# A change to a kernel

A Trainium2 kernel in raw Bass. Each change is traced through the code before it is run; then its result is given, and at the end why.

## The inputs

From the reference program:

~~~python
D_MODEL = 1024
BATCH = 1
SEQ = 256
DEPTH = 1
MLA_HEADS = 8
MLA_Q_RANK = 384
MLA_KV_RANK = 256
MLA_NOPE = 64
MLA_ROPE = 32
MLA_V = 64
MLA_SCALE = 1.0 / math.sqrt(MLA_NOPE + MLA_ROPE)
ROPE_THETA = 10000.0
FOX_HEADS = 8
FOX_DIM = 64
FOX_SCALE = 1.0 / math.sqrt(FOX_DIM)
D_FF = 2816
CONV_WIDTH = 3
BLOCK_Q = 128
EPS = 1e-6
N_ADA = 6
IN_SPLITS = (
    MLA_Q_RANK,
    MLA_KV_RANK,
    MLA_ROPE,
    FOX_HEADS * FOX_DIM,
    FOX_HEADS * FOX_DIM,
    FOX_HEADS * FOX_DIM,
    FOX_HEADS,
    D_MODEL,
    D_MODEL,
)
D_IN = sum(IN_SPLITS)
IN_OFFSETS = tuple(int(v) for v in np.cumsum(IN_SPLITS)[:-1])
D_MIX = D_MODEL
D_CONV = D_MIX // 2
D_ATTN = D_MIX - D_CONV
CONV_GROUPS = 8
HEAD_DIM = 64
V_DIM = 2 * HEAD_DIM
N_HEADS = D_ATTN // V_DIM
Q_WIDTH = N_HEADS * 2 * HEAD_DIM
D_IN_2 = 3 * D_CONV + 2 * Q_WIDTH + N_HEADS * V_DIM
Q_BLOCK = 128
N_EXPERT_GROUPS = 4
EXPERTS_PER_GROUP = 8
TOP_K = 2
D_EXPERT = D_MODEL // 2
_drawn_inputs = setup_inputs
def setup_inputs(seed=0):
    out = dict(first_inputs(seed))
    for name, value in second_inputs(seed + 1).items():
        if name != "x":
            out[name + "_2"] = value
    return out
def setup_inputs(seed=0):
    import zlib
    import numpy as np
    out = dict(_drawn_inputs(seed))
    spreads = {}
    factors = {'q_norm_g': 3.365,
     'kv_norm_g': 2.671,
     'conv_b': 3.641,
     'q_norm_g_2': 2.728,
     'k_norm_g_2': 3.502,
     'lambda_k2_2': 3.998,
     'conv_out_g_2': 11.115,
     'attn_subln_g_2': 12.358,
     'ffn_norm_g_2': 5.17}
    for name, (base, spread) in spreads.items():
        noise = np.random.default_rng([zlib.crc32(name.encode()), seed]).standard_normal(out[name].shape)
        drawn = base * np.exp(spread * noise) if base else spread * noise
        out[name] = __import__('jax').numpy.asarray(drawn.astype(out[name].dtype))
    for name, factor in factors.items():
        out[name] = (out[name] * factor).astype(out[name].dtype)
    return out
~~~

## The kernel

This version passes the check below. Parts that the changes do not touch are left out, as marked.

~~~python
import math
from contextlib import ExitStack
import numpy as np
import concourse.bass as bass
from concourse import mybir
F32 = mybir.dt.float32
F32R = mybir.dt.float32r
I32 = mybir.dt.int32
ALU = mybir.AluOpType
ACT = mybir.ActivationFunctionType
AX_X = mybir.AxisListType.X
P = 128
SEQ = 256
TT = SEQ // P
D = 1024
KD = D // P
# ... lines 17 to 19 left out
HEADS = 8
# ... lines 21 to 23 left out
ATT = HEADS * VDIM
# ... lines 25 to 43 left out
ROW = {}
_at = 0
for _name, _n in (("c", 8), ("b_ada", 48), ("mix_g", 8), ("q_g", 3), ("kv_g", 2), ("ffn_g", 8), ("fin_g", 8),
                  ("attn_g2", 8), ("conv_w2", 12), ("conv_out_g2", 4), ("subln", 1), ("ffn_g2", 8),
                  ("qg2", 1), ("kg2", 1), ("lam", 4)):
    ROW[_name] = _at
    _at += _n
assert _at <= P
ROW["conv_w0"], ROW["conv_w1"], ROW["conv_w2_ff"], ROW["conv_b"] = P, P + 2 * FT, 2 * P, 2 * P + 2 * FT
ROWS_TOTAL = 16 * (13 + 3 + 4 + 4)
# ... lines 54 to 59 stand in the diff
    for _ in range(3):
        e = math.floor(math.log2(rest))
        q = 2.0 ** (e - 7)
        parts.append(math.floor(rest / q) * q)
        rest -= parts[-1]
    return parts + [float(np.float32(rest))]
def build(nc, t, out):
    ctx = ExitStack()
    sems = {}
    def S(name):
        if name not in sems:
            sems[name] = ctx.enter_context(nc.semaphore(name))
        return sems[name]
    def sb(name, shape, dt=F32):
        return ctx.enter_context(nc.sbuf_tensor(name, shape, dt))
    with ctx:
        ps = ctx.enter_context(nc.psum_tensor("ps", [P, 8, 512], F32))
# ... lines 77 to 82 left out
        hH = sb("hH", [P, KD, SEQ], F32R)
        hL = sb("hL", [P, KD, SEQ], F32R)
        aH = sb("aH", [P, 12, SEQ], F32R)
        aL = sb("aL", [P, 12, SEQ], F32R)
        xT = sb("xT", [P, KD, SEQ])
# ... lines 88 to 90 left out
        colT = sb("colT", [P, 3 * P])
        adaT = sb("adaT", [P, 6 * KD])
        cact = sb("cact", [P, KD])
        scale_m = sb("scale_m", [P, KD])
        scale_f = sb("scale_f", [P, KD])
        scale_2 = sb("scale_2", [P, KD])
        r12 = sb("r12", [P, TT])
        ident = sb("ident", [P, P])
# ... lines 99 to 107 left out
        bf_b = sb("bf_b", [P, HEADS])
# ... lines 109 to 143 left out
        prob = wc[:, 0:1152].rearrange("p (b n) -> p b n", b=3)
        pT = wc[:, 1152:1920].rearrange("p (b n) -> p b n", b=2)
# ... lines 146 to 159 left out
        kn = flatE[:, 4096:5120].rearrange("p (t n) -> p t n", t=TT)
# ... lines 161 to 185 left out
        hnH = aH[:, 0:8, :].rearrange("p a b -> p (a b)").rearrange("p (t d) -> p t d", t=TT)
        hnL = aL[:, 0:8, :].rearrange("p a b -> p (a b)").rearrange("p (t d) -> p t d", t=TT)
# ... lines 188 to 197 left out
        def rows_of(w, c0, n, k0=0, kn=None):
            v = w.rearrange("(k p) n -> p k n", p=P)
            return v[:, k0:(kn or v.shape[1] - k0) + k0, c0:c0 + n]
        items = []
        def item(name, kn, n, srcs, per_chunk, acc=None):
            chunks = [(k, min(per_chunk, kn - k)) for k in range(0, kn, per_chunk)] if per_chunk else []
            items.append({"name": name, "kn": kn, "n": n, "srcs": srcs, "chunks": chunks, "acc": acc})
        def ada_item(third, i):
            item(f"ada{third}{i}", 2, 2048, [(0, 2048, rows_of(W["w_ada"], 2048 * third, 2048, 2 * i, 2))], 0)
        o = np.cumsum([0, Q_RANK, KV_RANK + ROPE, 512, 512, 520, 512, 512, 512, 512]).tolist()
        win = {nm: (o[i], o[i + 1] - o[i]) for i, nm in enumerate(["cq", "ckv", "fq", "fk", "fv", "g0", "g1", "g2", "g3"])}
        def in_item(nm, acc):
            c0, n = win[nm]
            item(nm, KD, n, [(0, n, rows_of(W["w_in"], c0, n))], 2, acc)
        def half_item(nm, i, w, kn, n, acc):
            item(f"{nm}{i}", kn, n, [(0, n, rows_of(W[w], n * i, n))], 2, acc)
        for i in range(4):
            ada_item(0, i)
# ... lines 216 to 218 left out
        ada_item(1, 0)
        in_item("fk", 2)
        ada_item(1, 1)
        in_item("fv", 0)
        ada_item(1, 2)
        half_item("uq", 0, "w_uq", 3, 384, 2)
        half_item("uq", 1, "w_uq", 3, 384, 0)
        half_item("ukv", 0, "w_ukv", 2, 512, 2)
        ada_item(1, 3)
# ... lines 228 to 237 stand in the diff
            item(f"up{j}", KD, 512, [(0, 256, rows_of(W["w_up"], 256 * j, 256)),
                                     (256, 256, rows_of(W["w_up"], D_FF + 256 * j, 256))], 2, 2 - 2 * (j % 2))
        def wide_item(nm, w, k0, kn):
            item(nm, kn, D, [(0, D, rows_of(W[w], 0, D, k0, kn))], 1)
# ... lines 242 to 250 left out
        for nm, c, acc in (("q2", 3, 0), ("k2", 4, 2), ("v2", 5, 0), ("xc", 0, 2), ("cg", 2, 0), ("bg", 1, 0)):
            item(nm, KD, 512, [(0, 512, rows_of(W["w_in_2"], 512 * c, 512))], 2, acc)
        wide_item("w2o_attn", "w_out_2", 4, 4)
        wide_item("w2o_conv", "w_out_2", 0, 4)
        IT = {}
        n_chunk = n_ada = 0
        loaded = [0] * SLOTS
        for i, it in enumerate(items):
# ... lines 259 to 262 left out
            n_chunk += len(it["chunks"])
            it["c1"] = n_chunk
            n_ada += not it["chunks"]
            it["ada"] = n_ada
            IT[it["name"]] = it
        base_loaded = list(loaded)
        def slot_view(it):
            return slot(it["slot"])[:, 0:it["kn"] * it["n"]].rearrange("p (k n) -> p k n", n=it["n"])
        def raw_chunk(it, ci):
            k0, kn = it["chunks"][ci]
            return slot(it["slot"])[:, k0 * it["n"]:(k0 + kn) * it["n"]], kn * it["n"]
        GATE_STEPS = [a for a in range(2 * HEADS) if a % 4 != 3]
        def split_gate(split, i):
            if i < 12:
                split(f"g{1 + i // 4}", i % 4, i % 4 + 1)
            else:
                split(f"om{(i - 12) // 2}", i % 2, i % 2 + 1)
# ... lines 280 to 285 left out
        def _(sp):
            for i, it in enumerate(items):
                if i >= RING1:
                    before = items[i - RING1]
                    if before["chunks"]:
# ... lines 291 to 295 left out
            def load_pair(e, wait):
                for part, w in enumerate((w_gate, w_upx, w_downx)):
                    if wait is not None:
                        sp.wait_ge(S("expert_used"), wait + part)
                    for j in range(2):
                        s = 2 * part + j
                        kn = 8 if part < 2 else 4
# ... lines 303 to 308 left out
            for s in (0, 1, 2, 4, 5, 3):
                part, j = divmod(s, 2)
                if s < RING1:
                    last = max((it for it in items if it["slot"] == s), key=lambda it: it["c1"])
                    sp.wait_ge(S("chunk_low"), last["c1"])
# ... lines 314 to 374 left out
        def _(act):
# ... lines 376 to 380 left out
            def split(name, a=0, b=None):
                it = IT[name]
                for ci in range(a, len(it["chunks"]) if b is None else b):
                    c = it["c0"] + ci
                    if ci == 0:
                        act.wait_ge(S(f"slot{it['slot']}_loaded"), it["loaded"])
                    if c >= CHUNKS:
                        act.wait_ge(S("chunk_used"), c - CHUNKS + 1)
                    src, n = raw_chunk(it, ci)
                    nc.scalar.activation(wh[:, c % CHUNKS, 0:n], src, ACT.Copy).then_inc(S("chunk_high"), 1)
            def done(name):
                act.wait_ge(S("chunk_used"), IT[name]["c1"])
# ... lines 393 to 423 left out
            def norm_square(n, k, ready):
                act.wait_ge(S("xT_ready"), ready)
# ... lines 426 to 438 left out
            nc.scalar.activation(cact[:], colT[:, ROW["c"]:ROW["c"] + KD], ACT.Silu).then_inc(S("cact"), 1)
# ... lines 440 to 457 left out
            for i in range(2):
                nc.scalar.activation(fqT[:, 2 * i:2 * i + 2, :].rearrange("p a b -> p (a b)"), ps[:, IT["fq"]["acc"] + i, :],
                                     ACT.Copy, scale=FOX_SCALE).then_inc(S("fq_out"), 1)
# ... lines 461 to 463 left out
            for i in range(2):
                nc.scalar.activation(fkT[:, 2 * i:2 * i + 2, :].rearrange("p a b -> p (a b)"), ps[:, IT["fk"]["acc"] + i, :],
                                     ACT.Copy).then_inc(S("fk_out"), 1)
# ... lines 467 to 469 left out
            for j in range(5):
                act.wait_ge(S("lat_turned"), j // 2 + 1)
                g = colT[:, ROW["q_g"] + j:ROW["q_g"] + j + 1]
                nc.scalar.activation(aH[:, j, :], ps[:, 4 + j // 2, 256 * (j % 2):256 * (j % 2) + 256], ACT.Copy, scale=g)\
# ... lines 474 to 480 left out
            def uq_out(i):
                for tt in range(TT):
                    nc.scalar.activation(q_tok[:, tt, 4 * i:4 * i + 4, :].rearrange("p h n -> p (h n)"),
                                         ps[:, IT[f"uq{i}"]["acc"] + tt, 0:384], ACT.Copy).then_inc(S("uq_out"), 1)
            def ukv_out(i):
                for tt in range(TT):
                    kv = ps[:, IT[f"ukv{i}"]["acc"] + tt, :].rearrange("p (h n) -> p h n", h=4)
                    nc.scalar.activation(k_tok[:, tt, 4 * i:4 * i + 4, 0:NOPE], kv[:, :, 0:NOPE], ACT.Copy)\
                        .then_inc(S("ukv_out"), 1)
                    nc.scalar.activation(v_tok[:, tt, 256 * i:256 * i + 256].rearrange("p (h n) -> p h n", h=4),
                                         kv[:, :, NOPE:NOPE + VDIM], ACT.Copy).then_inc(S("ukv_out"), 1)
# ... lines 492 to 501 left out
            def gate_out(j):
# ... lines 503 to 505 left out
                for i in range(2):
                    nc.scalar.activation(sig[:, 4 * j + 2 * i:4 * j + 2 * i + 2, :].rearrange("p a b -> p (a b)"),
                                         ps[:, IT[f"g{j}"]["acc"] + i, :], ACT.Copy).then_inc(S("gate_out"), 1)
            split("g1", 0, 2)
            gate_out(0)
            for i in range(4):
                act.wait_ge(S("k_turned"), i + 1)
                nc.scalar.activation(kT[0:QK, 2 * i:2 * i + 2, :].rearrange("p a b -> p (a b)"), ps[0:QK, 6 + i % 2, :],
                                     ACT.Copy).then_inc(S("kT_out"), 1)
            def exps(a):
                act.wait_ge(S("att_max"), a + 1)
                for tt, (c0, n) in enumerate(((0, P), (P, 2 * P))):
                    v = prob[:, a % 3, c0:c0 + n]
                    nc.scalar.activation(v, v, ACT.Exp, bias=nmax[:, a % 3, tt:tt + 1],
                                         accum_out=rsum[:, a % 3, tt:tt + 1]).then_inc(S("att_exp"), 1)
            def turn_out(a):
                act.wait_ge(S("att_turned"), a + 1)
                if a >= 2:
                    act.wait_ge(S("att_pv"), a - 1)
# ... lines 525 to 531 stand in the diff
            for a in range(N1):
                if a + 1 < N1:
                    exps(a + 1)
                if a in GATE_STEPS:
                    split_gate(split, GATE_STEPS.index(a) + CHUNKS - 1)
                turn_out(a)
                if a in GATE_STEPS and GATE_STEPS.index(a) % 4 == 3:
                    gate_out(1 + GATE_STEPS.index(a) // 4)
                if a >= 2 and a % 2 == 0:
                    o_high(a // 2 - 1)
            split("om1", 1)
            o_high(HEADS - 1)
            for i in range(2):
                split(f"of{i}")
# ... lines 546 to 550 left out
            for m in range(KD):
                act.wait_ge(S("y_ready"), m // 2 + 1)
                nc.scalar.activation(hH[:, m, :], yF[:, m, :], ACT.Copy).then_inc(S("y_high"), 1)
            split("wo1")
            split("up0", 0, 3)
            norm_squares(1)
            split("up0", 3)
            norm_high(1, adaT[:, SH_F:SH_F + KD])
            def conv_first(j):
# ... lines 560 to 562 left out
                for m in range(4):
                    tile = 2 * j + m if m < 2 else FT + 2 * j + m - 2
                    nc.scalar.activation(conv[:, j % 2, m, :], ps[:, IT[f"up{j}"]["acc"] + m // 2, 256 * (m % 2):256 * (m % 2) + 256],
                                         ACT.Identity, scale=colT[:, ROW["conv_w2_ff"] + tile:ROW["conv_w2_ff"] + tile + 1],
                                         bias=colT[:, ROW["conv_b"] + tile:ROW["conv_b"] + tile + 1]).then_inc(S("conv_1"), 1)
# ... lines 568 to 571 left out
            def ff_high(j):
                act.wait_ge(S("act_f"), j + 1)
                if j >= UP_A:
                    act.wait_ge(S("chunk_used"), IT["dn2"]["c1"])
                k = 2 * j if j < UP_A else 2 * (j - UP_A)
                nc.scalar.activation(aH[:, k:k + 2, :], actF[:, j % 2], ACT.Copy).then_inc(S("ff_high"), 1)
# ... lines 578 to 598 left out
            for k in range(KD):
                norm_square(2, k, XT_BASE[2] + k + 1)
                nc.scalar.activation(n_t[:, k, :], xT[:, k, :], ACT.Square,
                                     scale=colT[:, ROW["fin_g"] + k:ROW["fin_g"] + k + 1]).then_inc(S("norm_sq"), 1)
# ... lines 603 to 616 left out
            for tt in range(TT):
                nc.scalar.activation(v2[:, tt, :], ps[:, IT["v2"]["acc"] + tt, :], ACT.Copy).then_inc(S("v2_out"), 1)
# ... lines 619 to 622 left out
            for i in range(2):
                nc.scalar.activation(cz[:, 2 * i:2 * i + 2, :].rearrange("p a b -> p (a b)"), ps[:, IT["xc"]["acc"] + i, :],
                                     ACT.Copy).then_inc(S("xc_out"), 1)
            for i in range(2):
                act.wait_ge(S("k2_turned"), i + 1)
                nc.scalar.activation(kT2[:, 2 * i:2 * i + 2, :].rearrange("p a b -> p (a b)"), ps[:, 6 + i, :], ACT.Copy,
                                     scale=colT[:, ROW["kg2"]:ROW["kg2"] + 1]).then_inc(S("kT2_out"), 1)
            N2 = 2 * N_HEADS2
            def turn_out2(h):
# ... lines 632 to 634 left out
                nc.scalar.activation(pT[:, h % 2, :], ps[:, 4 + h % 2, 0:3 * P], ACT.Copy).then_inc(S("diff_pT"), 1)
            w2c = ROW["conv_w2"]
            exps(N1)
            for st in range(N2):
# ... lines 639 to 646 left out
                if st == 4:
                    act.wait_ge(S("cg_out"), 2)
                    for m in range(4):
                        nc.scalar.activation(cy[:, m, :], cz[:, m, :], ACT.Copy, scale=colT[:, w2c + 8 + m:w2c + 9 + m])\
# ... lines 651 to 656 left out
            for i in range(2):
                act.wait_ge(S("o2_turned"), i + 1)
                nc.scalar.activation(aH[:, 4 + 2 * i:6 + 2 * i, :].rearrange("p a b -> p (a b)"), ps[:, 4 + i, :], ACT.Copy,
# ... lines 660 to 662 left out
            nc.scalar.activation(aH[:, 0:4, :], mixF, ACT.Copy).then_inc(S("mix_high"), 1)
            split("w2o_conv", 2)
            norm_squares(4)
            for i in range(4):
                act.wait_ge(S("hn_turned"), i + 1)
                nc.scalar.activation(hnH[:, i // 2, 512 * (i % 2):512 * (i % 2) + 512], ps[:, 4 + i % 2, :], ACT.Copy)\
                    .then_inc(S("hn_high"), 1)
            for i in range(4):
                act.wait_ge(S("res_turned"), i + 1)
                nc.scalar.activation(y_acc[:, i // 2, 512 * (i % 2):512 * (i % 2) + 512], ps[:, i, :], ACT.Copy)\
# ... lines 673 to 677 left out
            def gather_out(first, count):
                for i in range(4):
                    act.wait_ge(S("gathered"), count + i)
                    nc.scalar.activation(xg[:, 2 * i:2 * i + 2, :].rearrange("p a b -> p (a b)"), ps[:, 6 + i % 2, :], ACT.Copy)\
                        .then_inc(S("xg_out"), 1)
            act.wait_ge(S("npass_ready"), 1)
            n = act.value_load(npass[0:1, 0:1], min_val=1, max_val=SEQ // CAP)
            with act.Fori(0, n) as p:
                gather_out(True, p * (4 * TURNS + 4) + 1)
                with act.Fori(0, TURNS) as g:
                    turn = p * TURNS + g
                    act.wait_ge(S("put_turned"), turn + 1)
                    nc.scalar.activation(putT.rearrange("p a b -> p (a b)"), ps[:, 5, :], ACT.Copy).then_inc(S("putT_out"), 1)
                    for r in range(2):
# ... lines 692 to 696 left out
                        nc.scalar.activation(eactT.rearrange("p a b -> p (a b)"), ps[:, 2, :], ACT.Copy).then_inc(S("e_actT"), 1)
                        act.wait_ge(S("expert_used"), turn * 6 + 3 * r + 3)
                        nc.scalar.activation(eout, ps[:, 3:5, :].rearrange("p a b -> p (a b)"), ACT.Copy)\
                            .then_inc(S("e_out"), 1)
        @block.tensor
# ... lines 702 to 708 stand in the diff
                main = n if n > 520 else min(n, 512)
                k0, kn = it["chunks"][ci]
                c = it["c0"] + ci
# ... lines 712 to 717 stand in the diff
                    if by_token:
                        for tt in range(TT):
                            ts = slice(tt * P, tt * P + P)
                            o_ = ps[:, b0 + tt, 0:main]
                            mm(o_, xh[:, k, ts], h[:, 0:main], st, False)
                            mm(o_, xl[:, k, ts], h[:, 0:main], False, False)
                            ins = mm(o_, xh[:, k, ts], l[:, 0:main], False, sp_)
                            if n > main:
                                o_ = ps[:, 4, tt * (n - main):(tt + 1) * (n - main)]
                                mm(o_, xh[:, k, ts], h[:, main:n], st and tt == 0, False)
                                mm(o_, xl[:, k, ts], h[:, main:n], False, False)
                                ins = mm(o_, xh[:, k, ts], l[:, main:n], False, sp_)
                    else:
                        for m in range(n // P):
                            cs = slice(m * P, m * P + P)
                            o_ = ps[:, b0 + m // 2, 256 * (m % 2):256 * (m % 2) + 256]
                            mm(o_, h[:, cs], xh[:, k, :], st and m % 2 == 0, False)
                            mm(o_, h[:, cs], xl[:, k, :], False, False)
# ... lines 736 to 745 stand in the diff
                w = slot_view(it)
                for kk in range(2):
                    k = 2 * i + kk
                    for q in range(4):
                        ins = mm(ps[32 * q:32 * q + 1, 7, :], cact[:, k:k + 1], w[:, kk, 512 * q:512 * q + 512],
                                 k == 0, k == KD - 1)
                ins.then_inc(S("ada_used"), 1)
            def ada_turn(third):
                pe.wait_ge(S("ada_row"), third + 1)
                for s in range(4):
                    ins = nc.tensor.transpose(ps[:, 6, s * P:s * P + P], ada_rows[third][:, s * P:s * P + P], ident[:])
                ins.then_inc(S("ada_turned"), 1)
            def norm_sums(n, bank):
                for k in range(KD):
                    pe.wait_ge(S("norm_sq"), SQ_BASE[n] + (2 * k + 1 if n == 2 else k + 1))
                    ins = mm(ps[:, bank, 0:SEQ], ones, n_sq[:, k, :], k == 0, k == KD - 1)
                    if n == 2:
                        pe.wait_ge(S("norm_sq"), SQ_BASE[n] + 2 * k + 2)
                        ins = mm(ps[:, bank, SEQ:2 * SEQ], ones, n_t[:, k, :], False, k == KD - 1)
                ins.then_inc(S("norm_sum"), 1)
            def norm_spread(ready, count, src, bank, c0=0):
                pe.wait_ge(S(ready), count)
                for tt in range(TT):
                    ins = mm(ps[:, bank, c0 + tt * P:c0 + tt * P + P], src[:, tt:tt + 1].to_broadcast([P, P]), ident[:],
# ... lines 770 to 773 left out
            for i in range(3):
                ins = nc.tensor.transpose(ps[:, 0, i * P:i * P + P], rows[:, i, :], ident[:])
            ins.then_inc(S("rows_turned"), 1)
            pe.wait_ge(S("x_loaded"), 16)
            for i in range(4):
                for kk in range(2):
                    for tt in range(TT):
                        k = 2 * i + kk
                        ins = nc.tensor.transpose(ps[:, 1 + i, 256 * kk + P * tt:256 * kk + P * tt + P],
                                                  x_tok[:, tt, k * P:k * P + P], ident[:])
# ... lines 784 to 788 left out
            for i in range(4):
                ada_part(0, i)
            ada_turn(0)
            linear("cq", hH, hL, True, ready=("norm_in", [IN_BASE[0] + k + 1 for k in range(KD)]))
# ... lines 793 to 796 left out
            ada_part(1, 0)
# ... lines 798 to 805 left out
            for j in range(5):
                for tt in range(TT):
                    src = cqkv[:, tt, j * P:j * P + P]
                    ins = nc.tensor.transpose(ps[:, 4 + j // 2, 256 * (j % 2) + P * tt:256 * (j % 2) + P * tt + P], src, ident[:])
# ... lines 810 to 820 left out
            linear("uq0", aH, aL, True)
            pe.wait_ge(S("fv_out"), 2)
            linear("uq1", aH, aL, True)
            pe.wait_ge(S("uq_out"), 2)
            linear("ukv0", aH[:, 3:5], aL[:, 3:5], True)
            ada_part(1, 3)
            pe.wait_ge(S("uq_out"), 4)
            linear("ukv1", aH[:, 3:5], aL[:, 3:5], True)
            pe.wait_ge(S("ukv_out"), 4)
            pe.wait_ge(S("f_out"), 2)
            for ci in range(4):
                if ci == 1:
                    ada_turn(1)
                chunk("g0", ci, hH, hL, False)
            pe.wait_ge(S("rope_done"), 1)
            for i in range(4):
                for src, bank, sem, free in ((q_tok, 4, "q_turned", "qT_out"), (k_tok, 6, "k_turned", "kT_out")):
                    if i >= 2:
                        pe.wait_ge(S(free), i - 1)
                    elif bank == 6 and i == 0:
                        pe.wait_ge(S("ada_cols"), 2)
                    for hh in range(2):
                        for tt in range(TT):
                            c0 = 256 * hh + P * tt
                            ins = nc.tensor.transpose(ps[0:QK, bank + i % 2, c0:c0 + P], src[:, tt, 2 * i + hh, :], ident[:])
                    ins.then_inc(S(sem), 1)
            def scores(a):
                if a >= 2:
                    pe.wait_ge(S("att_in"), a - 1)
                h = a % HEADS
                for tt, (c0, n) in enumerate(((0, P), (P, 2 * P))):
                    o_ = ps[:, 2 + a % 2, c0:c0 + n]
                    qs = slice(tt * P, tt * P + P)
                    if a < HEADS:
                        r = slice(64 * (h % 2), 64 * (h % 2) + 64)
                        mm(o_, fqT[r, h // 2, qs], fkT[r, h // 2, 0:n], tt == 0, False)
                        ins = mm(o_, ident[0:HEADS, h:h + 1].to_broadcast([HEADS, P]), nFT[:, 0:n], False, True)
                    else:
                        ins = mm(o_, qT[0:QK, h, qs], kT[0:QK, h, 0:n], tt == 0, True)
                ins.then_inc(S("att_logits"), 1)
            def turn(a):
                pe.wait_ge(S("att_p"), a + 1)
                if a >= 2:
                    pe.wait_ge(S("att_pT"), a - 1)
                for i, c0 in enumerate((0, P, 2 * P)):
                    ins = nc.tensor.transpose(ps[:, 4 + a % 2, i * P:i * P + P], prob[:, a % 3, c0:c0 + P], ident[:])
                ins.then_inc(S("att_turned"), 1)
            def values(a):
                pe.wait_ge(S("att_pT"), a + 1)
                j = a // 2
                if a % 2 == 0 and j >= 2:
                    pe.wait_ge(S("o_low"), j - 1)
# ... lines 873 to 880 stand in the diff
            pe.wait_ge(S("qT_out"), 4)
            pe.wait_ge(S("kT_out"), 4)
            pe.wait_ge(S("ukv_out"), 8)
            scores(0)
            scores(1)
            for a in range(N1):
                if a + 2 < N1:
                    scores(a + 2)
                if a in GATE_STEPS:
                    i = GATE_STEPS.index(a)
                    if i and i % 4 == 0:
                        pe.wait_ge(S("gate_out"), 2 * (i // 4) + 2)
                    chunk(f"g{1 + i // 4}", i % 4, hH, hL, False)
# ... lines 894 to 916 stand in the diff
            norm_spread("norm_rstd", 2, rstd, 5)
            for j in range(UP_A):
                if j >= 2:
                    pe.wait_ge(S("act_f"), j - 1)
                linear(f"up{j}", hH, hL, False, ready=("norm_in", [IN_BASE[1] + k + 1 for k in range(KD)]) if j == 0 else None)
            for i in range(3):
                pe.wait_ge(S("ff_low"), 2 * i + 2)
                linear(f"dn{i}", aH[:, 4 * i:4 * i + 4], aL[:, 4 * i:4 * i + 4], False, 4, i == 0, False)
# ... lines 925 to 927 left out
            for i in range(3, 6):
                pe.wait_ge(S("ff_low"), min(2 * i + 2, 11))
                k = 4 * (i - 3)
                linear(f"dn{i}", aH[:, k:k + 4], aL[:, k:k + 4], False, 4, False, i == 5)
# ... lines 932 to 934 left out
            norm_spread("norm_r12", 1, r12, 3, SEQ)
            linear("q2", hH, hL, True, ready=("norm_in", [IN_BASE[3] + k + 1 for k in range(KD)]))
# ... lines 937 to 945 left out
            for src, bank, ready, sem in ((qn, 4, "qn", "q2_turned"), (kn, 6, "kn", "k2_turned")):
                pe.wait_ge(S(ready), 1)
                for i in range(2):
                    for hh in range(2):
                        for tt in range(TT):
                            h = 2 * i + hh
                            ins = nc.tensor.transpose(ps[:, bank + i, 256 * hh + P * tt:256 * hh + P * tt + P],
                                                      src[:, tt, h * P:h * P + P], ident[:])
                    ins.then_inc(S(sem), 1)
            def scores2(a):
# ... lines 956 to 959 left out
                for tt, (c0, n) in enumerate(((0, P), (P, 2 * P))):
                    ins = mm(ps[:, 2 + a % 2, c0:c0 + n], qT2[r, h, tt * P:tt * P + P], kT2[r, h, 0:n], tt == 0, True)
                ins.then_inc(S("att_logits"), 1)
            def turn2(h):
# ... lines 964 to 966 left out
                for i, c0 in enumerate((0, P, 2 * P)):
                    ins = nc.tensor.transpose(ps[:, 4 + h % 2, i * P:i * P + P], prob[:, (N1 + 2 * h) % 3, c0:c0 + P], ident[:])
                ins.then_inc(S("diff_turned"), 1)
            def values2(h):
# ... lines 971 to 976 left out
                mm(ps[:, 6 + h % 2, P:2 * P], pT[:, h % 2, 2 * P:3 * P], v2[:, 1, vs], False, True).then_inc(S("diff_pv"), 1)
# ... lines 978 to 1127 left out
        def _(dve):
# ... lines 1129 to 1134 left out
            def split(name, a=0, b=None):
                it = IT[name]
                for ci in range(a, len(it["chunks"]) if b is None else b):
                    c = it["c0"] + ci
                    dve.wait_ge(S("chunk_high"), c + 1)
                    src, n = raw_chunk(it, ci)
                    V.tensor_tensor(wl[:, c % CHUNKS, 0:n], src, wh[:, c % CHUNKS, 0:n].bitcast(F32), ALU.subtract)\
                        .then_inc(S("chunk_low"), 1)
            def done(name):
                dve.wait_ge(S("chunk_used"), IT[name]["c1"])
            def mean_sq(dst, src, width, sem):
                V.tensor_scalar(dst, src, 1.0 / width, EPS, ALU.mult, ALU.add).then_inc(S(sem), 1)
            def norm_mean(bank):
                link(V.tensor_tensor(n_diag, ps[:, bank, 0:SEQ].rearrange("p (t n) -> p t n", t=TT),
                                     ident[:].unsqueeze(1).to_broadcast([P, TT, P]), ALU.mult))
                link(V.tensor_reduce(ssq[:, 0:TT], n_diag, AX_X, ALU.add))
                mean_sq(ms[:, 0:TT], ssq[:, 0:TT], D, "norm_ms")
            def norm_apply(n, bc, scale, shift, beside=None):
                def low(k):
                    dve.wait_ge(S("norm_high"), IN_BASE[n] + k + 1)
                    if shift is None:
                        ins = V.tensor_tensor(hL[:, k, :], n_t[:, k, :], hH[:, k, :].bitcast(F32), ALU.subtract)
                    else:
                        ins = V.scalar_tensor_tensor(out=hL[:, k, :], in0=n_t[:, k, :], scalar=shift[:, k:k + 1],
                                                     in1=hH[:, k, :].bitcast(F32), op0=ALU.add, op1=ALU.subtract)
# ... lines 1160 to 1175 left out
            V.tensor_copy(colT[:], ps[:, 0, 0:3 * P]).then_inc(S("cols"), 1)
# ... lines 1177 to 1188 left out
            link(V.tensor_scalar(trig[:, 1], trig[:, 1], magic, None, ALU.add))
            link(V.tensor_scalar(trig[:, 1], trig[:, 1], magic, None, ALU.subtract))
            cur = trig[:, 0]
            for part in two_pi_parts():
                link(V.scalar_tensor_tensor(out=trig[:, 2], in0=trig[:, 1], scalar=-part, in1=cur, op0=ALU.mult, op1=ALU.add))
# ... lines 1194 to 1196 left out
            link(V.tensor_tensor(scale_2[:], colT[:, ROW["fin_g"]:ROW["fin_g"] + KD], colT[:, ROW["attn_g2"]:ROW["attn_g2"] + KD],
                                 ALU.mult))
            dve.wait_ge(S("norm_sum"), 1)
            norm_mean(4)
            dve.wait_ge(S("rope_sin"), 2)
# ... lines 1202 to 1215 stand in the diff
                .then_inc(S("ada_cols"), 1)
            dve.wait_ge(S("ada_cols"), 1)
            dve.wait_ge(S("norm_bc"), 1)
            norm_apply(0, ps[:, 5, 0:SEQ], scale_m, adaT[:, SH_M:SH_M + KD], "cq")
            split("ckv")
            done("cq")
            for tt in range(TT):
                V.tensor_copy(cqkv[:, tt, 0:Q_RANK], ps[:, IT["cq"]["acc"] + tt, 0:Q_RANK]).then_inc(S("lat_copied"), 1)
            split("fq", 0, 2)
            done("ckv")
            for tt in range(TT):
                V.tensor_copy(cqkv[:, tt, Q_RANK:CKQ], ps[:, IT["ckv"]["acc"] + tt, 0:CKQ - Q_RANK]).then_inc(S("lat_copied"), 1)
            split("fq", 2)
            dve.wait_ge(S("lat_sq"), 4)
            link(V.tensor_scalar(ms[:, 0:2], ssq[:, 0:2], 1.0 / Q_RANK, EPS, ALU.mult, ALU.add))
# ... lines 1231 to 1233 left out
            for j, (c0, n) in enumerate(((0, Q_RANK), (Q_RANK, KV_RANK))):
# ... lines 1235 to 1242 left out
            link(V.tensor_tensor(fz[:, 0], ps[:, 4, 0:TT * HEADS].rearrange("p (t h) -> p t h", t=TT),
                                 bf_b[:].unsqueeze(1).to_broadcast([P, TT, HEADS]), ALU.add))
# ... lines 1245 to 1247 left out
            for tt in range(TT):
                V.tensor_copy(fv_tok[:, tt, :], ps[:, IT["fv"]["acc"] + tt, :]).then_inc(S("fv_out"), 1)
            for j in range(5):
                dve.wait_ge(S("lat_high"), min(2 * (j // 2) + 2, 5))
                g = colT[:, ROW["q_g"] + j:ROW["q_g"] + j + 1]
                V.scalar_tensor_tensor(out=aL[:, j, :], in0=ps[:, 4 + j // 2, 256 * (j % 2):256 * (j % 2) + 256], scalar=g,
                                       in1=aH[:, j, :].bitcast(F32), op0=ALU.mult, op1=ALU.subtract).then_inc(S("lat_low"), 1)
            dve.wait_ge(S("fz_ln"), 1)
            V.tensor_tensor(fz[:, 2], fz[:, 0], fz[:, 1], ALU.subtract).then_inc(S("logf"), 1)
            dve.wait_ge(S("f_cum"), 2)
            V.tensor_copy(f_tok[:].rearrange("p t h -> p (t h)"), ps[:, 6, 256:256 + TT * HEADS]).then_inc(S("f_out"), 1)
            V.tensor_scalar(nFT[:], ps[0:HEADS, 5, 0:256], -1.0, None, ALU.mult).then_inc(S("f_out"), 1)
            split("uq1")
# ... lines 1261 to 1266 stand in the diff
            def rope(x1, x2, cos_b, sin_b, tmp_a, tmp_b, last_sem):
                V.tensor_tensor(tmp_a, x2, sin_b, ALU.mult)
                link(V.tensor_tensor(tmp_b, x1, sin_b, ALU.mult))
                V.tensor_tensor(x1, x1, cos_b, ALU.mult)
                link(V.tensor_tensor(x2, x2, cos_b, ALU.mult))
                V.tensor_tensor(x1, x1, tmp_a, ALU.subtract)
                ins = V.tensor_tensor(x2, x2, tmp_b, ALU.add)
# ... lines 1274 to 1282 left out
            for tt in range(TT):
                V.tensor_copy(k_tok[:, tt, :, NOPE:QK], cqkv[:, tt, r0:r0 + ROPE].unsqueeze(1).to_broadcast([P, HEADS, ROPE]))
            dve.wait_ge(S("uq_out"), 4)
            ta = wc[:, 1408:1664].rearrange("p (t h n) -> p t h n", t=TT, h=HEADS)
            tb = wc[:, 1664:1920].rearrange("p (t h n) -> p t h n", t=TT, h=HEADS)
            cos_b = cos_t.unsqueeze(2).to_broadcast([P, TT, HEADS, HALF])
            sin_b = sin_t.unsqueeze(2).to_broadcast([P, TT, HEADS, HALF])
# ... lines 1290 to 1295 left out
            def logits_in(a):
# ... lines 1297 to 1300 left out
                if 3 <= a < 2 * HEADS + 3:
                    dve.wait_ge(S("att_turned"), min(a - 2, 2 * HEADS))
                if a >= 2 * HEADS + 3:
                    dve.wait_ge(S("diff_turned"), (a - 3 - 2 * HEADS) // 2 + 1)
                bank = 2 + a % 2
                src = ps[:, bank, 0:3 * P]
                if a < HEADS:
                    for tt, (c0, n) in enumerate(((0, P), (P, 2 * P))):
                        ins = V.scalar_tensor_tensor(out=prob[:, b, c0:c0 + n], in0=src[:, c0:c0 + n],
                                                     scalar=f_tok[:, tt, a:a + 1], in1=mask[:, c0:c0 + n],
                                                     op0=ALU.add, op1=ALU.add)
                elif a < 2 * HEADS:
                    ins = V.scalar_tensor_tensor(out=prob[:, b, :], in0=src, scalar=MLA_SCALE, in1=mask[:],
                                                 op0=ALU.mult, op1=ALU.add)
                else:
                    ins = V.tensor_tensor(prob[:, b, :], src, mask[:], ALU.add)
                ins.then_inc(S("att_in"), 1)
                dve.wait_ge(S("att_in"), a + 1)
                V.tensor_reduce(nmax[:, b, 0:1], prob[:, b, 0:P], AX_X, ALU.max, negate=True)
                V.tensor_reduce(nmax[:, b, 1:2], prob[:, b, P:3 * P], AX_X, ALU.max, negate=True).then_inc(S("att_max"), 1)
            def norm_p(a):
                b = a % 3
                dve.wait_ge(S("att_exp"), 2 * a + 2)
                link(V.reciprocal(rinv[:, b, :], rsum[:, b, :]))
                V.tensor_scalar(prob[:, b, 0:P], prob[:, b, 0:P], rinv[:, b, 0:1], None, ALU.mult)
                V.tensor_scalar(prob[:, b, P:3 * P], prob[:, b, P:3 * P], rinv[:, b, 1:2], None, ALU.mult)\
# ... lines 1327 to 1333 stand in the diff
            logits_in(0)
            for a in range(N1):
                if a + 1 < N1:
                    logits_in(a + 1)
                if a in GATE_STEPS:
                    split_gate(split, GATE_STEPS.index(a) + CHUNKS - 1)
                norm_p(a)
                if a >= 3 and a % 2 == 1:
# ... lines 1342 to 1347 stand in the diff
                    m = 4 * i + 2 * j
                    dve.wait_ge(S("sig_ready"), i + 1 + (2 if name == "of" else 0))
                    src = ps[:, IT[f"{name}{i}"]["acc"] + j, :].rearrange("p (a b) -> p a b", a=2)
                    if name == "om":
                        V.tensor_tensor(yF[:, m:m + 2, :], sig[:, m:m + 2, :], src, ALU.mult).then_inc(S("om_out"), 1)
                    else:
                        link(V.tensor_tensor(sig[:, 8 + m:10 + m, :], sig[:, 8 + m:10 + m, :], src, ALU.mult))
                        V.tensor_tensor(yF[:, m:m + 2, :], yF[:, m:m + 2, :], sig[:, 8 + m:10 + m, :], ALU.add)\
# ... lines 1356 to 1361 stand in the diff
            split("wo0")
            for i in range(2):
                o_proj("of", i)
# ... lines 1365 to 1374 stand in the diff
                    .then_inc(S(sem), 1)
            for i in range(2):
                done(f"wo{i}")
                for j in range(4):
                    residual(4 * i + j, ps[:, IT[f"wo{i}"]["acc"] + j // 2, 256 * (j % 2):256 * (j % 2) + 256],
# ... lines 1380 to 1388 stand in the diff
            def conv_rest(j):
                dve.wait_ge(S("conv_1"), 4 * j + 4)
                for tap, row in ((1, "conv_w1"), (2, "conv_w0")):
                    for m in range(4):
                        tile = 2 * j + m if m < 2 else FT + 2 * j + m - 2
                        src = ps[:, IT[f"up{j}"]["acc"] + m // 2, 256 * (m % 2):256 * (m % 2) + 256 - tap]
                        v = conv[:, j % 2, m, tap:SEQ]
                        ins = V.scalar_tensor_tensor(out=v, in0=src, scalar=colT[:, ROW[row] + tile:ROW[row] + tile + 1], in1=v,
                                                     op0=ALU.mult, op1=ALU.add)
# ... lines 1398 to 1405 left out
            def ff_low(j):
                dve.wait_ge(S("ff_high"), j + 1)
                k = 2 * j if j < UP_A else 2 * (j - UP_A)
                V.tensor_tensor(aL[:, k:k + 2, :], actF[:, j % 2], aH[:, k:k + 2, :].bitcast(F32), ALU.subtract)\
# ... lines 1410 to 1432 left out
            for m in range(KD):
                residual(m, ps[:, 4 + m // 2, 256 * (m % 2):256 * (m % 2) + 256], adaT[:, G_F + m:G_F + m + 1], "xT_ready")
# ... lines 1435 to 1437 left out
            link(V.tensor_tensor(n_diag, ps[:, 2, SEQ:2 * SEQ].rearrange("p (t n) -> p t n", t=TT),
                                 ident[:].unsqueeze(1).to_broadcast([P, TT, P]), ALU.mult))
            link(V.tensor_reduce(ssq[:, TT:2 * TT], n_diag, AX_X, ALU.add))
# ... lines 1441 to 1448 left out
            for k in range(KD):
                V.scalar_tensor_tensor(out=xT[:, k, :], in0=xT[:, k, :], scalar=colT[:, ROW["fin_g"] + k:ROW["fin_g"] + k + 1],
                                       in1=ps[:, 3, 0:SEQ], op0=ALU.mult, op1=ALU.mult).then_inc(S("xT_ready"), 1)
# ... lines 1452 to 1456 left out
            def tok_out(name, dst):
                done(name)
                for tt in range(TT):
                    V.tensor_copy(dst[:, tt, :], ps[:, IT[name]["acc"] + tt, :]).then_inc(S(f"{name}_out"), 1)
# ... lines 1461 to 1567 left out
            V.tensor_tensor(aL[:, 0:4, :], mixF, aH[:, 0:4, :].bitcast(F32), ALU.subtract).then_inc(S("mix_low"), 1)
# ... lines 1569 to 1578 left out
            for k in range(KD):
                V.scalar_tensor_tensor(out=n_sq[:, k, :], in0=xT[:, k, :], scalar=colT[:, ROW["ffn_g2"] + k:ROW["ffn_g2"] + k + 1],
                                       in1=ps[:, 5, 0:SEQ], op0=ALU.mult, op1=ALU.mult).then_inc(S("norm_in"), 1)
# ... lines 1582 to 1653 left out
            with dve.Fori(0, n) as p:
                with dve.Fori(0, TURNS) as g:
                    turn = p * TURNS + g
                    gidx = p * (TURNS + 1) + g
                    for r in range(2):
# ... lines 1659 to 1667 left out
                        for i in range(4):
# ... lines 1669 to 1672 left out
                            V.tensor_tensor(v, v, ps[:, 6 + i % 2, :], ALU.add).then_inc(S("y_sum"), 1)
                dve.wait_ge(S("gathered"), p * (4 * (TURNS + 1)) + 4 * (TURNS + 1))
                dve.wait_ge(S("put_half"), p * (2 * (TURNS + 1)) + 2 * (TURNS + 1))
                V.tensor_scalar(slot_no[:], slot_no[:], float(CAP), None, ALU.add).then_inc(S("slot_next"), 1)
# ... lines 1677 to 1703 left out
~~~

## The check

Each version is built for the chip and then run in the instruction-level simulator with its race detector on. The run must end, and the outputs must be finite and agree with the reference within bounds. A version can fail by a data race, a semaphore race, a deadlock, NaN or inf, wrong values, a read of memory that it has not written, or a refusal by the build. The simulator fills memory that was never written with NaN and refuses most reads of bytes that still belong to an earlier tile.

## Change 1, to the kernel above

~~~diff
--- before.py
+++ after.py
@@ -54,6 +54,7 @@
 XT_BASE = {0: 0, 1: 4, 2: 4 + KD, 4: 4 + 3 * KD}
 SQ_BASE = {0: 0, 1: KD, 2: 2 * KD, 4: 4 * KD}
 IN_BASE = {0: 0, 1: KD, 3: 2 * KD, 4: 3 * KD}
+ADA_AFTER_GATE = {1: (0,), 2: (1, 2), 3: (3,)}
 SH_M, SC_M, G_M, SH_F, SC_F, G_F = (i * KD for i in range(6))
 def two_pi_parts():
     parts, rest = [], 2 * math.pi
@@ -228,10 +229,11 @@
         half_item("ukv", 1, "w_ukv", 2, 512, 0)
         for i, acc in enumerate((2, 0, 0, 0)):
             in_item(f"g{i}", acc)
-        for i, (nm, w) in enumerate((("om", "w_o_mla"), ("of", "w_o_fox"))):
+            for j in ADA_AFTER_GATE.get(i, ()):
+                ada_item(2, j)
+        for nm, w in (("om", "w_o_mla"), ("of", "w_o_fox")):
             for j in range(2):
                 half_item(nm, j, w, 4, 512, 2 - 2 * j)
-                ada_item(2, 2 * i + j)
         for j in range(2):
             half_item("wo", j, "w_out", KD, 512, 2 - 2 * j)
         def up_item(j):
@@ -525,7 +527,9 @@
                 nc.scalar.activation(pT[:, a % 2, :], ps[:, 4 + a % 2, 0:3 * P], ACT.Copy).then_inc(S("att_pT"), 1)
             def o_high(j):
                 act.wait_ge(S("att_pv"), 2 * j + 2)
-                nc.scalar.activation(aH[:, (j + 4) % 8, :], ps[:, 6 + j % 2, 0:SEQ], ACT.Copy).then_inc(S("o_high"), 1)
+                if j:
+                    act.wait_ge(S("o_low"), j)
+                nc.scalar.activation(aH[:, (j + 4) % 8, :], ps[:, 6, 256 * (j % 2):256 * (j % 2) + SEQ], ACT.Copy).then_inc(S("o_high"), 1)
             N1 = 2 * HEADS
             split("g1", 2, 3)
             exps(0)
@@ -702,7 +706,7 @@
         def _(pe):
             def mm(o_, l, r, start, stop):
                 return nc.tensor.matmul(o_, l, r, start=start, stop=stop, skip_group_check=True)
-            def chunk(name, ci, xh, xl, by_token, banks=None, first=True, last=True):
+            def chunk(name, ci, xh, xl, by_token, banks=None, first=True, last=True, ready=None):
                 it = IT[name]
                 n = it["n"]
                 b0 = it["acc"] if banks is None else banks
@@ -712,6 +716,8 @@
                 pe.wait_ge(S("chunk_low"), c + 1)
                 for kk in range(kn):
                     k = k0 + kk
+                    if ready is not None:
+                        pe.wait_ge(S(ready[0]), ready[1][k])
                     st, sp_ = first and k == 0, last and k == it["kn"] - 1
                     h = wh[:, c % CHUNKS, kk * n:(kk + 1) * n]
                     l = wl[:, c % CHUNKS, kk * n:(kk + 1) * n]
@@ -736,10 +742,8 @@
                             ins = mm(o_, l[:, cs], xh[:, k, :], False, sp_)
                 ins.then_inc(S("chunk_used"), 1)
             def linear(name, xh, xl, by_token, banks=None, first=True, last=True, ready=None):
-                for ci, (k0, kn) in enumerate(IT[name]["chunks"]):
-                    if ready is not None:
-                        pe.wait_ge(S(ready[0]), ready[1][k0 + kn - 1])
-                    chunk(name, ci, xh, xl, by_token, banks, first, last)
+                for ci in range(len(IT[name]["chunks"])):
+                    chunk(name, ci, xh, xl, by_token, banks, first, last, ready)
             def ada_part(third, i):
                 it = IT[f"ada{third}{i}"]
                 pe.wait_ge(S(f"slot{it['slot']}_loaded"), it["loaded"])
@@ -873,8 +877,9 @@
                 h = a % HEADS
                 v = fv_tok if a < HEADS else v_tok
                 r = slice(64 * (a % 2), 64 * (a % 2) + 64)
-                mm(ps[r, 6 + j % 2, 0:SEQ], v[:, 0, 64 * h:64 * h + 64], pT[:, a % 2, 0:SEQ], True, False)
-                mm(ps[r, 6 + j % 2, P:SEQ], v[:, 1, 64 * h:64 * h + 64], pT[:, a % 2, SEQ:SEQ + P], False, True)\
+                c0 = 256 * (j % 2)
+                mm(ps[r, 6, c0:c0 + SEQ], v[:, 0, 64 * h:64 * h + 64], pT[:, a % 2, 0:SEQ], True, False)
+                mm(ps[r, 6, c0 + P:c0 + SEQ], v[:, 1, 64 * h:64 * h + 64], pT[:, a % 2, SEQ:SEQ + P], False, True)\
                     .then_inc(S("att_pv"), 1)
             N1 = 2 * HEADS
             pe.wait_ge(S("gate_out"), 2)
@@ -894,23 +899,22 @@
                 turn(a)
                 if a >= 1:
                     values(a - 1)
+                if a in GATE_STEPS and GATE_STEPS.index(a) % 4 == 3:
+                    for j in ADA_AFTER_GATE[1 + GATE_STEPS.index(a) // 4]:
+                        ada_part(2, j)
             values(N1 - 1)
             pe.wait_ge(S("o_low"), HEADS)
             linear("om0", aH, aL, False)
-            ada_part(2, 0)
+            ada_turn(2)
             pe.wait_ge(S("gate_out"), 8)
             linear("om1", aH, aL, False)
-            ada_part(2, 1)
             pe.wait_ge(S("om_out"), 2)
             linear("of0", aH[:, 4:8], aL[:, 4:8], False)
-            ada_part(2, 2)
             pe.wait_ge(S("om_out"), 4)
             linear("of1", aH[:, 4:8], aL[:, 4:8], False)
-            ada_part(2, 3)
             y_low = ("y_low", [1] * 4 + [2] * 4)
             pe.wait_ge(S("y_ready"), 2)
             linear("wo0", hH, hL, False, ready=y_low)
-            ada_turn(2)
             pe.wait_ge(S("y_ready"), 4)
             linear("wo1", hH, hL, False)
             norm_sums(1, 4)
@@ -1202,14 +1206,16 @@
             link(V.tensor_tensor(trig[:, 1], trig[:, 4], trig[:, 4], ALU.mult))
             V.tensor_scalar(trig[:, 4], trig[:, 1], -2.0, 1.0, ALU.mult, ALU.add).then_inc(S("trig"), 1)
             sin_t, cos_t = trig[:, 3], trig[:, 4]
-            def ada_out(third):
+            def ada_row_out(third):
                 dve.wait_ge(S("ada_used"), 4 * third + 4)
                 V.tensor_copy(ada_rows[third], ps[:, 7, :]).then_inc(S("ada_row"), 1)
+            def ada_out(third):
                 dve.wait_ge(S("ada_turned"), third + 1)
                 src = ps[:, 6, :].rearrange("p (s q r) -> p q s r", s=4, q=4)[:, :, :, 0]
                 dst = adaT[:, 16 * third:16 * third + 16].rearrange("p (q s) -> p q s", q=4)
                 b = colT[:, ROW["b_ada"] + 16 * third:ROW["b_ada"] + 16 * third + 16].rearrange("p (q s) -> p q s", q=4)
                 link(V.tensor_tensor(dst, src, b, ALU.add))
+            ada_row_out(0)
             ada_out(0)
             V.scalar_tensor_tensor(out=scale_m[:], in0=adaT[:, SC_M:SC_M + KD], scalar=1.0,
                                    in1=colT[:, ROW["mix_g"]:ROW["mix_g"] + KD], op0=ALU.add, op1=ALU.mult)\
@@ -1261,6 +1267,7 @@
             split("ukv0")
             split("ukv1")
             split("g0", 0, 2)
+            ada_row_out(1)
             ada_out(1)
             V.tensor_copy(lam[:, 4:5], adaT[:, 0:1]).then_inc(S("ada_cols"), 1)
             split("g0", 2)
@@ -1327,7 +1334,7 @@
                     .then_inc(S("att_p"), 1)
             def o_low(j):
                 dve.wait_ge(S("o_high"), j + 1)
-                V.tensor_tensor(aL[:, (j + 4) % 8, :], ps[:, 6 + j % 2, 0:SEQ], aH[:, (j + 4) % 8, :].bitcast(F32),
+                V.tensor_tensor(aL[:, (j + 4) % 8, :], ps[:, 6, 256 * (j % 2):256 * (j % 2) + SEQ], aH[:, (j + 4) % 8, :].bitcast(F32),
                                 ALU.subtract).then_inc(S("o_low"), 1)
             N1 = 2 * HEADS
             split("g1", 2, 3)
@@ -1342,6 +1349,8 @@
                     o_low((a - 3) // 2)
             split("om1", 1)
             o_low(HEADS - 1)
+            dve.wait_ge(S("att_turned"), 2 * HEADS)
+            ada_row_out(2)
             def o_proj(name, i):
                 done(f"{name}{i}")
                 for j in range(2):
@@ -1356,6 +1365,10 @@
                             .then_inc(S("y_ready"), 1)
             split("of0")
             o_proj("om", 0)
+            ada_out(2)
+            V.scalar_tensor_tensor(out=scale_f[:], in0=adaT[:, SC_F:SC_F + KD], scalar=1.0,
+                                   in1=colT[:, ROW["ffn_g"]:ROW["ffn_g"] + KD], op0=ALU.add, op1=ALU.mult)\
+                .then_inc(S("ada_cols"), 1)
             split("of1")
             o_proj("om", 1)
             dve.wait_ge(S("om_out"), 4)
@@ -1365,10 +1378,6 @@
                 dve.wait_ge(S("y_high"), 4 * i + 4)
                 V.tensor_tensor(hL[:, 4 * i:4 * i + 4, :], yF[:, 4 * i:4 * i + 4, :], hH[:, 4 * i:4 * i + 4, :].bitcast(F32),
                                 ALU.subtract).then_inc(S("y_low"), 1)
-            ada_out(2)
-            V.scalar_tensor_tensor(out=scale_f[:], in0=adaT[:, SC_F:SC_F + KD], scalar=1.0,
-                                   in1=colT[:, ROW["ffn_g"]:ROW["ffn_g"] + KD], op0=ALU.add, op1=ALU.mult)\
-                .then_inc(S("ada_cols"), 1)
             split("wo1")
             def residual(m, src, scale, sem):
                 V.scalar_tensor_tensor(out=xT[:, m, :], in0=src, scalar=scale, in1=xT[:, m, :], op0=ALU.mult, op1=ALU.add)\
@@ -1380,9 +1389,9 @@
                              adaT[:, G_M + 4 * i + j:G_M + 4 * i + j + 1], "xT_ready")
                 if i == 0:
                     split("up0", 0, 3)
-            split("up0", 3)
             dve.wait_ge(S("norm_sum"), 2)
             norm_mean(4)
+            split("up0", 3)
             dve.wait_ge(S("ada_cols"), 3)
             dve.wait_ge(S("norm_bc"), 2)
             norm_apply(1, ps[:, 5, 0:SEQ], scale_f, adaT[:, SH_F:SH_F + KD])
~~~

### Trace

1. Hunks in order.
- `ADA_AFTER_GATE`: new table, {1:(0), 2:(1,2), 3:(3)}.
- Items: `ada2*` move from between the `om`/`of` items to behind g1, g2 and g3.
- ACT `o_high`: new wait `o_low >= j`; the source becomes bank 6, columns 256*(j%2), in place of bank 6+j%2.
- PE `chunk`/`linear`: the `ready` wait moves from once a chunk to once a k.
- PE `values`: output goes to bank 6 halves.
- PE loop: `ada_part(2, j)` runs inside the attention loop (bank 7); `ada_turn(2)` (bank 6) follows om0.
- DVE: `ada_out` is split into `ada_row_out` and `ada_out`; third 2 gets its row copy after `o_low(7)` behind an `att_turned >= 16` wait, and its output after `o_proj("om", 0)`.
- DVE `o_low`: reads a half of bank 6.
- DVE: `split("up0", 3)` moves behind `norm_mean(4)`.

2. Items against use. GATE_STEPS is 0,1,2,4,5,6,8,9,10,12,13,14. Index%4 == 3 falls at indices 3, 7, 11, which are a = 4, 9, 14, giving `ADA_AFTER_GATE[1]`, `[2]`, `[3]`. PE then consumes g1, ada20, g2, ada21, ada22, g3, ada23, om0, which is the item order. Each third has four parts, so `ada_used` reaches 12, and `ada_row_out(2)` waits for 4*2+4 = 12. The ring refill lines are partly left out; since use order equals load order, no printed cycle appears.

3. Does the new ACT wait close a cycle? `o_high(j)` stands at ACT a = 2j+2 and needs `o_low(j-1)`, which stands at DVE a = 2j+1 after `norm_p(2j+1)`. That needs exps(2j+1), issued on ACT at a = 2j. First: o_high(1) at a=4 needs o_low(0) at DVE a=3, exps(3) at ACT a=2. Last: o_high(7) after the loop needs o_low(6) at DVE a=15, exps(15) at ACT a=14. All needed ACT work precedes the wait, so there is no cycle here.

4. `ready` per k. For `y_low` the list is [1]*4+[2]*4, and k runs 0..7; for `norm_in` the values are IN_BASE+k+1. Each k waits before its own matmuls, so its hH/hL slice is still covered. `y_low` 2 comes after `y_high` 8, independent of PE's wo0. Closed.

5. Accumulation in the shared bank. `values(a)` issues a start=True matmul and at once the second into the same half. The Trainium skill's PSUM page says a first matmul clears written-bits, not data, for the whole bank in its quadrants. For a=2 this clears bits of half 0 on partitions 0–63, but the half-0 pair of a=0 has already been issued in order and closed. Data in half 0 stays. No partial sum is lost, so wrong values do not follow.

6. Is bank 6 held by one engine at a time? The unchanged guard in `values` is `if a % 2 == 0 and j >= 2: pe.wait_ge(S("o_low"), j - 1)`. It was sized for two buffers: j=2 waits for o_low(0), j=3 for o_low(1). For j=1 (a=2) there is no `o_low` wait at all. Formerly j=1 used bank 7 while bank 6 was being read; now both are bank 6.

7. Does another wait order a=2 behind the readers of j=0? `values(2)` waits for `att_pT >= 3`, raised by `turn_out(2)`. ACT at a=2 runs `turn_out(2)` and only then `o_high(0)`, so that semaphore precedes the read. On PE, `values(2)` follows `turn(3)`, which waits for `att_p >= 4`, raised by DVE's `norm_p(3)`. DVE at a=3 runs `norm_p(3)` and only then `o_low(0)`. `norm_p(3)` needs `att_exp >= 8` from exps(3), issued on ACT at a=2 before `o_high(0)`. The other PE work in the a=3 trip, `scores(5)`, waits for `att_in >= 4`, from logits_in(3), earlier still. Step 3 is no gate for PE either. Nothing puts `o_high(0)` or `o_low(0)` before `values(2)`.

8. Overlap in numbers. `o_low(0)` reads ps[:, 6, 0:256], all four quadrants. `values(2)` writes ps[0:64, 6, 256:512], quadrants 0 and 1. The columns are disjoint, but bank × quadrant is shared. The PSUM page counts a TensorE write against a VectorE or ScalarE read in one bank × quadrant as a collision even on disjoint columns, with wrong data returned. After `norm_p(3)` DVE goes straight to `o_low(0)` while PE needs only three transposes before `values(2)`, if `att_pT` is ready; the two are close in time.

9. Middle trip: a=8, j=4 waits for `o_low >= 3`, i.e. o_low(2), while o_low(3) reads half 1 of the same bank. Last even trip: a=14, j=7 waits for `o_low >= 6`, i.e. o_low(5), while o_low(6) at DVE a=15 is still free. The same gap stands on each pair. The new wait in `o_high` orders ACT against DVE only, leaving PE unguarded.

10. Remaining places. `ada_part(2, ·)` writes bank 7 rows; attention no longer touches bank 7, and PE passed `kT_out >= 4` before `scores(0)`, so the k-turn readers of that bank are done. `ada_row_out(2)` waits for `ada_used` 12, so its bank 7 read follows the writes. `ada_turn(2)` waits for `ada_row >= 3`, and PE had `o_low >= 8` before om0, so bank 6 is free. `ada_out(2)` waits for `ada_turned >= 3`; PE issues that right after om0, needing only DVE work placed earlier. The backing bytes of `ada_rows[2]` are defined in lines left out. `scale_f` is written earlier than before and read after `ada_cols >= 3`.

11. `norm_mean(4)` ahead of `split("up0", 3)`: it needs `norm_sum` 2, from PE after wo1 and ACT `norm_squares(1)`, which stands before ACT's `split("up0", 3)`. DVE had already split wo1 and up0 0–2. No cycle.

12. Weighing: values, counts and the moved ada work hold on the printed lines. The unguarded fact is PE writing one half of bank 6 while ACT or DVE reads the other, unordered from a=2 onward. A detector that counts bank conflicts should meet it in the first attention trips. The forecast is a data race in the form of a PSUM bank conflict.

Verdict before the run: it fails with a data race (chance of passing: 12 in 100).

### Result

The version failed with a data race.

~~~text
PsumBankConflict: PSUM bank conflict (core 0): PE WRITE(ps) and the earlier Activation READ(ps) both use PSUM bank 6, partitions 0-31, and nothing orders them: the earlier instruction is Activation instruction #129 and engine PE is only synchronized with Activation instructions through #128.
Prior Instruction I-569 : ACT Activation wait:S[att_pv]>=2 out=[dt.float32r@aH_set+1024:[[3072, 128], [1, 256]]] in=[dt.float32@ps_set+3072:[[4096, 128], [1, 256]], 0, 1, 0] func=ActivationFunctionType.Copy  update:S[o_high]++1
Current Instruction I-2262 :  PE Matmult wait:S[att_pT]>=3 out=[dt.float32@ps_set+3328:[[4096, 64], [1, 256]]] in=[dt.float32@wc_set+1152:[[1920, 128], [1, 256]], dt.float32@wa_set+2176:[[3072, 128], [1, 64]]] start_tensor_calc=True stop_tensor_calc=False tile_size=(128, 64) tile_position=(0, 0) 
~~~

## Trying a fix

Steps 6 to 8 found it. I-569, reading ps+3072, is `o_high(0)`; I-2262, writing ps+3328, is the first matmul of `values(2)`. Both use bank 6, and `att_pT` 3 precedes that read. Each new pair must wait for `o_low` to reach j, from j = 1.

~~~diff
--- before.py
+++ after.py
@@ -873,6 +873,6 @@
                 pe.wait_ge(S("att_pT"), a + 1)
                 j = a // 2
-                if a % 2 == 0 and j >= 2:
-                    pe.wait_ge(S("o_low"), j - 1)
+                if a % 2 == 0 and j >= 1:
+                    pe.wait_ge(S("o_low"), j)
                 h = a % HEADS
                 v = fv_tok if a < HEADS else v_tok
~~~

`o_low(j-1)` follows `o_high(j-1)`, so one wait covers both readers. The new risk is a cycle: `values(2j)` in PE trip 2j+1 needs DVE's `o_low(j-1)` in trip 2j+1, whose inputs are `norm_p(2j+1)`, ACT's trip 2j and `values(2j-1)`, all issued earlier. The last pair needs 7, reached at DVE a=15. A fault hidden in the moved `ada2` work or in left-out lines stays possible, but the printed counts fit. Chance of passing: 88 in 100.

The patched version passed the check.

The run confirms that `o_low` >= j, asked before each pair from j = 1, orders the bank 6 reads before the next pair's writes, and that the wait closes no cycle; the patched version was not run on a chip. It cures the fault with no more order than one shared bank needs. It gives up the overlap of `values(2j)` with `o_high(j-1)` and `o_low(j-1)`. The `ada2` move stays.

## Why change 1 failed

The rule is the Trainium skill's, on its PSUM page: a TensorE write and a ScalarE or VectorE read in one bank and quadrant collide even on disjoint columns. Before the change, neighbouring values of j used banks 6 and 7. A bank was reused only at distance two, which the guard `j >= 2` with `o_low` >= j - 1 covered. A chip is harmed whenever the two overlap in time; not run.

The trace in hindsight. No step needs correcting on what the runs show. Step 7 decided the case, by showing that the waits in front of `values(2)` are all met without `o_high(0)` or `o_low(0)`. Step 8 dwelt on `o_low(0)`, while the message names the ScalarE read, which step 7 also covers. The message says nothing of the later pairs in step 9; the patched guard orders them too. Step 10 left the bytes of `ada_rows[2]` open on omitted lines; the patched version keeps that work and passed.

To carry over. When two buffers that alternated between PSUM banks are packed into halves of one bank, recheck every reuse wait at distance one: disjoint columns do not separate TensorE's write from another engine's read in the same bank and quadrant.
